# A change to a kernel

A Trainium2 kernel in Tile. Each change is traced through the code before it is run; then its result is given, and at the end why.

## The inputs

From the reference program:

~~~python
D_MODEL = 1024
BATCH = 1
SEQ = 128
DEPTH = 1
DEC_BATCH = 1
DEC_SEQ = 1024
PAST_LEN = 128
GRID_W = 64
MLA_HEADS = 8
Q_LORA = 384
KV_LORA = 256
QK_NOPE = 64
QK_ROPE = 32
V_DIM = 64
QK_SCALE = (QK_NOPE + QK_ROPE) ** -0.5
QBLK = 128
ROPE_BASE = 10000.0
HG_HEADS = 8
HG_DK = 64
HG_DV = 64
CHUNK = 16
D_FF = 2816
EPS = 1e-6
N_MOD = 9
MLA_W = MLA_HEADS * V_DIM
HG_KW = HG_HEADS * HG_DK
HG_W = HG_HEADS * HG_DV
IN_SPLITS = (Q_LORA, KV_LORA, QK_ROPE, HG_KW, HG_KW, HG_KW, HG_W, HG_W, D_MODEL, D_MODEL)
D_IN = Q_LORA + KV_LORA + QK_ROPE + 3 * HG_KW + 2 * HG_W + 2 * D_MODEL
kernel_name = "hybrid_mla_hgrn2_prefix_dit_step"
_drawn_inputs = setup_inputs
def setup_inputs(seed: int = 0) -> dict:
    key = jax.random.key(seed)
    ks = list(jax.random.split(key, 32))
    D = D_MODEL
    def nrm(shape, s=1.0):
        return s * jax.random.normal(ks.pop(), shape, jnp.float32)
    def gain(shape):
        return 1.0 + nrm(shape, 0.1)
    return {
        "x_prompt": nrm((BATCH, SEQ, D)),
        "x_sample": nrm((DEC_BATCH, DEC_SEQ, D)),
        "cache_ckv": nrm((DEC_BATCH, DEPTH, PAST_LEN, KV_LORA)),
        "cache_krope": nrm((DEC_BATCH, DEPTH, PAST_LEN, QK_ROPE)),
        "state_hgrn": nrm((DEC_BATCH, DEPTH, 2, HG_HEADS, HG_DK, HG_DV), 0.5),
        "c": nrm((DEC_BATCH, D)),
        "c_ctx": nrm((D,)),
        "w_ada": nrm((DEPTH, D, N_MOD * D), 0.5 * D ** -0.5),
        "b_ada": nrm((DEPTH, N_MOD * D), 0.01),
        "norm_g": gain((DEPTH, 3, D)),
        "ffn1_w1": nrm((DEPTH, D, D_FF), D ** -0.5),
        "ffn1_w3": nrm((DEPTH, D, D_FF), D ** -0.5),
        "ffn1_w2": nrm((DEPTH, D_FF, D), D_FF ** -0.5),
        "ffn2_w1": nrm((DEPTH, D, D_FF), D ** -0.5),
        "ffn2_w3": nrm((DEPTH, D, D_FF), D ** -0.5),
        "ffn2_w2": nrm((DEPTH, D_FF, D), D_FF ** -0.5),
        "w_in": nrm((DEPTH, D, D_IN), D ** -0.5),
        "q_norm_g": gain((DEPTH, Q_LORA)),
        "w_qb": nrm((DEPTH, Q_LORA, MLA_HEADS * (QK_NOPE + QK_ROPE)), Q_LORA ** -0.5),
        "kv_norm_g": gain((DEPTH, KV_LORA)),
        "w_kvb": nrm((DEPTH, KV_LORA, MLA_HEADS * (QK_NOPE + V_DIM)), KV_LORA ** -0.5),
        "w_up_attn": nrm((DEPTH, MLA_W, D), MLA_W ** -0.5),
        "hg_gamma": nrm((2, DEPTH + 1, HG_KW), 0.5),
        "hg_norm_g": gain((DEPTH, HG_DV)),
        "w_up_rec": nrm((DEPTH, HG_W, D), HG_W ** -0.5),
        "w_out": nrm((DEPTH, D, D), D ** -0.5),
        "final_g": gain((D,)),
    }
def setup_inputs(seed=0):
    import zlib
    import numpy as np
    out = dict(_drawn_inputs(seed))
    spreads = {}
    factors = {'cache_ckv': 8.0,
     'cache_krope': 8.0,
     'state_hgrn': 8.0,
     'b_ada': 2.716,
     'q_norm_g': 8.0,
     'w_qb': 2.747,
     'hg_norm_g': 5.551}
    for name, (base, spread) in spreads.items():
        noise = np.random.default_rng([zlib.crc32(name.encode()), seed]).standard_normal(out[name].shape)
        drawn = base * np.exp(spread * noise) if base else spread * noise
        out[name] = __import__('jax').numpy.asarray(drawn.astype(out[name].dtype))
    for name, factor in factors.items():
        out[name] = (out[name] * factor).astype(out[name].dtype)
    return out
~~~

## The kernel

This version passes the check below. Parts that the changes do not touch are left out, as marked.

~~~python
from contextlib import ExitStack
from functools import partial
from itertools import chain
import concourse.bass as bass
import concourse.tile as tile
from concourse import mybir
from concourse.bass import ts
F32 = mybir.dt.float32
F32R = mybir.dt.float32r
BF16 = mybir.dt.bfloat16
U8 = mybir.dt.uint8
AF = mybir.ActivationFunctionType
ALU = mybir.AluOpType
AX = mybir.AxisListType
PSUM = bass.MemoryType.PSUM
DRAM = bass.MemoryType.DRAM
P = 128
D = 1024
KT = D // P
TL = 1024
TC = 128
T = TL + TC
TW = T + 4
CW = 384
NCH = T // CW
FF = 2816
NF = FF // P
ORDER = (2, 0, 1)
FINAL = (768, 1152), (0, 512), (512, 768)
H = 8
EPS = 1e-6
SIDE = (1, 2, 3, 4, 5, 6, 7, 8)
QKS = 96.0 ** -0.5
LB_MIN = 1e-8
def segs(c):
    lo, hi = c * CW, (c + 1) * CW
    r = []
    if lo < TL:
        r.append((lo, min(hi, TL), 0))
    if hi > TL:
        r.append((max(lo, TL), hi, 1))
    return r
def weave(gens):
    gens = list(gens)
    while gens:
        for g in list(gens):
            try:
                yield next(g)
            except StopIteration:
                gens.remove(g)
class Trunk:
    def __init__(self, tc, a, o):
        self.tc, self.nc, self.a, self.o = tc, tc.nc, a, o
    def run(self):
        self.due = False
        nc, tc, a = self.nc, self.tc, self.a
        with ExitStack() as st:
            self.cp = st.enter_context(tc.tile_pool(name="cp", bufs=1))
            self.wp = st.enter_context(tc.tile_pool(name="wp", bufs=1))
            self.tp = st.enter_context(tc.tile_pool(name="tp", bufs=25))
            self.dp = st.enter_context(tc.tile_pool(name="dp", bufs=1, space=DRAM))
            self.consts()
            self.xs = self.dp.tile([KT, P, T], F32, name="xs")
            self.modt = self.cp.tile([P, 9, KT, 2], F32, name="modt")
            self.gs = self.cp.tile([P, 3, KT, 2], F32, name="gs")
# ... lines 66 to 70 left out
                self.ffn(0, 2, 1)
            self.mixer()
            with ExitStack() as s1:
                self.ffn_pools(s1)
                self.ffn(1, 8, 3)
    def start(self):
        nc, a, fp, pp = self.nc, self.a, self.fp, self.pp
        self.sc = fp.tile([P, KT, 32], F32, tag="adaw", bufs=2, name="sc")
        nc.vector.memset(self.sc, 0.0)
        nc.scalar.activation(self.sc[:, :, 0:2], self.cc, AF.Silu)
        pin = self.tc.keep_in_program_order
        wada = lambda k: fp.tile([P, T], F32, tag=("hh", "hl")[k % 2], bufs=4, name="wada")
        for _ in self.ada_pe(1, wada):
            pass
        raw = fp.tile([P, 2, KT, P], F32, tag="cb", bufs=1, name="raw0")
        self.x = [self.tt(F32, f"x{k}") for k in range(KT)]
        load = lambda k: nc.sync.dma_start(self.x[k][:, :T], a["xT"][k])
        nc.sync.dma_start(raw[:, 0], a["w13"][0, 0, 0])
        load(0)
        nc.sync.dma_start(raw[:, 1], a["w13"][0, 0, 1])
        for k in range(1, KT):
            load(k)
        w0 = self.hl(raw[:, 0], [P, KT, P], nc.vector)
        self.new_rs()
        self.alloc_h()
        ps = [
            {c: pp.tile([P, CW], F32, tag=t, bufs=3, name=t) for c in ORDER} for t in ("up", "dn")
        ]
        m0 = self.ada_pe(0, wada)
        for k in range(KT):
            for c in ORDER:
                self.split(c, k, 0, pin)
            if k == 0:
                ws = w0, self.hl(raw[:, 1], [P, KT, P], nc.vector, pin)
            for c in ORDER:
                self.stat_first(c, k, pin)
            if k == KT - 1:
                w1 = self.load_w(a["w13"][0, 1, 0], KT, P)
                for c in ORDER:
                    self.stat_end(c)
            for j, (wh, wl) in enumerate(ws):
                for c in ORDER:
                    cs = slice(c * CW, (c + 1) * CW)
                    term = wh[:, k], wl[:, k], self.xh[k][:, cs], self.xl[k][:, cs]
                    self.mm3(ps[j][c], [term], start=k == 0, stop=k == KT - 1)
            for _ in range((0, 0, 0, 1, 2, 2, 2, 1)[k]):
                next(m0)
        next(m0, None)
        self.pre = w1, self.load_w(a["w13"][0, 1, 1], KT, P, pin)
        self.shift(0)
        self.early = []
        for j in range(2):
            pb = pp.tile([P, 2], F32, tag="ps1", bufs=1, name="pb")
            for k in range(KT):
                nc.tensor.matmul(pb, raw[:, j, k], self.modt[:, 0, k], start=k == 0, stop=k == KT - 1)
            bias = self.cp.tile([P, 2], F32, tag="bias", bufs=6, name="bias")
            nc.vector.tensor_copy(bias, pb)
            self.early.append((ps[j], bias))
        self.cb = fp.tile([P, 2, D], F32, tag="cb", bufs=1, name="cb")
        nc.sync.dma_start(self.cb.rearrange("p s d -> p (s d)"), a["cr"].to_broadcast([P, 2 * D]))
        nc.scalar.activation(self.cb, self.cb, AF.Silu)
    def new_rs(self):
        self.rs = self.tt(F32, "rs")
    def tt(self, dt, name):
        return self.tp.tile([P, TW], dt, tag="T", name=name)
    def consts(self):
        nc, cp, a = self.nc, self.cp, self.a
        self.cc = cp.tile([P, KT, 2], F32, name="cc")
        nc.sync.dma_start(self.cc, a["cc"])
        self.vec = cp.tile([P, 126], F32, name="vec")
        nc.sync.dma_start(self.vec, a["vecs"])
        self.ident = cp.tile([P, P], F32, name="ident")
        nc.sync.dma_start(self.ident, a["ident"])
        self.mask = cp.tile([P, 5, P], U8, name="mask")
        mf = self.tt(F32, "maskf")[:, : 5 * P]
        nc.scalar.dma_start(mf, a["mask"])
        nc.vector.tensor_copy(self.mask.rearrange("p a b -> p (a b)"), mf)
        self.ones = cp.tile([P, P], F32, name="ones")
        nc.vector.memset(self.ones, 1.0 / D)
        self.onesb = cp.tile([P, P], F32, name="onesb")
# ... lines 151 to 153 left out
        self.onesq = cp.tile([P, P], F32, name="onesq")
        nc.vector.memset(self.onesq, 1.0 / 384)
        self.onesk = cp.tile([P, P], F32, name="onesk")
        nc.vector.memset(self.onesk, 1.0 / 256)
        self.epst = cp.tile([P, 1], F32, name="epst")
        nc.vector.memset(self.epst, EPS)
        self.bada = self.vec[:, 0:72].rearrange("p (m k) -> p m k", m=9)
        self.ng = self.vec[:, 72:96].rearrange("p (m k) -> p m k", m=3)
        self.fg = self.vec[:, 96:104]
        self.qg = self.vec[:, 104:107]
# ... lines 164 to 166 left out
        mx = cp.tile([P, 8], F32, name="lbmx")
        e0 = cp.tile([P, 8], F32, name="lbe0")
        e1 = cp.tile([P, 8], F32, name="lbe1")
# ... lines 170 to 176 left out
        self.lb = cp.tile([P, 8], F32, name="lb")
        self.lb1 = cp.tile([P, 8], F32, name="lb1")
        nc.vector.tensor_mul(self.lb, e0, mx)
        nc.vector.tensor_scalar(self.lb1, self.lb, -1.0, 1.0, ALU.mult, ALU.add)
        nc.vector.tensor_scalar(self.lb, self.lb, LB_MIN, None, ALU.max)
    def ffn_pools(self, st):
        tc = self.tc
        self.st = "st", 1
        self.fp = st.enter_context(tc.tile_pool(name="fp", bufs=1, reuse_waits="tile"))
        self.pp = st.enter_context(tc.tile_pool(name="pp", bufs=1, space=PSUM, reuse_waits="tile"))
    def hl(self, raw, shape, eng=None, pin=lambda i: i, pool=None):
        pool, bufs, x = (pool, 1, "x") if pool else (self.wp, 3, "")
        wh = pool.tile(shape, F32R, tag="wh" + x, bufs=bufs, name="wh")
        pin(self.nc.scalar.copy(wh, raw))
        wl = pool.tile(shape, F32R, tag="wl" + x, bufs=bufs, name="wl")
        pin((eng or self.nc.gpsimd).tensor_sub(wl, raw, wh))
        return wh, wl
    def load_w(self, src, kt, m, pin=lambda i: i, pool=None):
        raw = self.wp.tile([P, kt, m], F32, tag="raw", bufs=2, name="raw")
        self.nc.sync.dma_start(raw, src)
        return self.hl(raw, [P, kt, m], None, pin, pool)
    def ada_pe(self, m, buf):
        nc, a = self.nc, self.a
        ps = self.pp.tile([P, 256], F32, tag="ps1", bufs=1, name="adap")
        for k in range(KT):
            w = buf(k)[:, :D]
            nc.sync.dma_start(w, a["w_ada"][k * P : (k + 1) * P, m * D : (m + 1) * D])
            for g in range(4):
                nc.tensor.matmul(
                    ps[32 * g : 32 * g + 32, :],
                    self.sc[:, k, :],
                    w[:, 256 * g : 256 * g + 256],
                    start=(k == 0),
                    stop=(k == KT - 1),
                    tile_position=(0, 32 * g),
                    skip_group_check=True,
                )
            yield
        row = self.fp.tile([P, 256], F32, tag="hf", bufs=2, name="adar")
        nc.scalar.copy(row, ps)
        pt = self.pp.tile([P, 2, P], F32, tag="ps1", bufs=1, name="adat")
        for q in range(2):
            nc.tensor.transpose(pt[:, q, :], row[:, q * P : (q + 1) * P], self.ident)
        nc.vector.tensor_tensor(
            self.modt[:, m].rearrange("p (g q) j -> p q g j", q=2),
            pt.rearrange("p q (g r) -> p q g r", r=32)[:, :, :, 0:2],
            self.bada[:, m].rearrange("p (g q) -> p q g", q=2).unsqueeze(3).to_broadcast([P, 2, 4, 2]),
            ALU.add,
        )
        self.ada_end(m)
    def ada_dve(self, m):
        nc, fp = self.nc, self.fp
        HD = D // 2
        acc = fp.tile([P, 2, KT, 2], F32, tag="adac", bufs=2, name="adac")
        for k in range(KT):
            for hf in range(2):
                cs = slice(hf * HD, (hf + 1) * HD)
                w = fp.tile([P, HD], F32, tag="adaw", bufs=2, name="wada")
                nc.sync.dma_start(w, self.a["w_aT"][m - 2, k, :, cs])
                for s in range(2):
                    junk = fp.tile([P, HD], BF16, tag="junk", bufs=1, name="junk")
                    o = acc[:, hf, k, s : s + 1]
                    i = nc.vector.scalar_tensor_tensor(
                        junk, w, 1.0, self.cb[:, s, cs], ALU.mult, ALU.mult, accum_out=o
                    )
                    if s == 0:
# ... lines 243 to 245 left out
        nc.vector.tensor_tensor(
            self.modt[:, m],
            acc[:, 0],
            self.bada[:, m].unsqueeze(2).to_broadcast([P, KT, 2]),
            ALU.add,
        )
        self.ada_end(m)
    def ada_end(self, m):
        nc = self.nc
        if m in (2, 8):
            nc.vector.tensor_scalar(self.modt[:, m], self.modt[:, m], 0.5, None, ALU.mult)
        if m % 3 == 1:
            nc.vector.scalar_tensor_tensor(
                self.gs[:, m // 3],
                self.modt[:, m],
                1.0,
                self.ng[:, m // 3].unsqueeze(2).to_broadcast([P, KT, 2]),
                ALU.add,
                ALU.mult,
            )
    def alloc_h(self):
        hl = [(self.tt(F32R, f"xh{k}"), self.tt(F32R, f"xl{k}")) for k in range(KT)]
        self.xh, self.xl = zip(*hl)
    def new_h(self, i):
        self.alloc_h()
        self.shift(i)
    def shift(self, i):
        nc = self.nc
        for k in range(KT):
            sh = self.modt[:, 3 * i, k, :]
            nc.vector.tensor_copy(self.xh[k][:, T : T + 2], sh)
            nc.vector.tensor_sub(self.xl[k][:, T : T + 2], sh, self.xh[k][:, T : T + 2])
    def lnexp(self):
        self.tc.keep_in_program_order(self.nc.scalar.preload_act_table_set("natural_log_exp_and_others"))
    def rstd(self, r, ps, w=CW):
        nc = self.nc
        t = self.fp.tile([P, max(w, CW)], F32, tag="hf" if w <= CW else "sq", bufs=2 if w <= CW else 3, name="rt")[:, :w]
        nc.scalar.activation(r, ps, AF.Ln, bias=self.epst)
        nc.scalar.activation(r, r, AF.Exp, scale=-0.5)
        nc.vector.scalar_tensor_tensor(t, ps, EPS, r, ALU.add, ALU.mult)
        nc.vector.scalar_tensor_tensor(t, t, -0.5, r, ALU.mult, ALU.mult)
        nc.vector.scalar_tensor_tensor(r, t, 1.5, r, ALU.add, ALU.mult)
    def stat(self, c, k):
        nc = self.nc
        cs = slice(c * CW, (c + 1) * CW)
        xv, acc = self.x[k][:, cs], self.rs[:, cs]
        sq = acc if k == 0 else self.fp.tile([P, CW], F32, tag="hf", bufs=2, name="sq")
        if k % 4 == 3:
            nc.vector.tensor_mul(sq, xv, xv)
        else:
            nc.scalar.activation(sq, xv, AF.Square)
        if k:
            nc.gpsimd.tensor_add(acc, acc, sq)
    def stat_first(self, c, k, pin):
        nc = self.nc
        cs = slice(c * CW, (c + 1) * CW)
        xv, acc = self.x[k][:, cs], self.rs[:, cs]
        sq = acc if k == 0 else self.fp.tile([P, CW], F32, tag="hf" if c == 1 else "sl", bufs=2 if c == 1 else 3, name="sq")
        if c == 1:
            nc.gpsimd.tensor_mul(sq, xv, xv)
            if k:
                pin(nc.vector.tensor_add(acc, acc, sq))
        else:
            pin(nc.scalar.activation(sq, xv, AF.Square))
            if k:
                nc.gpsimd.tensor_add(acc, acc, sq)
    def stat_end(self, c):
        if c == ORDER[0]:
            self.lnexp()
        ps = self.pp.tile([P, CW], F32, tag=self.st[0], bufs=self.st[1], name="nps")
        self.nc.tensor.matmul(ps, self.ones, self.rs[:, c * CW : (c + 1) * CW], start=True, stop=True)
        self.rstd(self.rs[:, c * CW : (c + 1) * CW], ps)
    def split(self, c, k, i, pin=lambda i: i):
        nc = self.nc
        for lo, hi, s in segs(c):
            g = self.gs[:, i, k, s : s + 1]
            xv, hv = self.x[k][:, lo:hi], self.xh[k][:, lo:hi]
            pin(nc.scalar.activation(hv, xv, AF.Identity, scale=g))
            pin(nc.vector.scalar_tensor_tensor(self.xl[k][:, lo:hi], xv, g, hv, ALU.mult, ALU.subtract))
    def finish(self, lo, hi):
        nc = self.nc
        r = self.rs[:, lo:hi]
        for k in range(KT):
            xv, g = self.x[k][:, lo:hi], self.fg[:, k : k + 1]
            if k % (2 if lo == 0 else 4) == 1:
                nc.scalar.activation(xv, xv, AF.Identity, scale=g)
                nc.gpsimd.tensor_mul(xv, xv, r)
            else:
                nc.vector.scalar_tensor_tensor(xv, xv, g, r, ALU.mult, ALU.mult)
            nc.sync.dma_start(self.o["yT"][k][:, lo:hi], xv)
    def mm3(self, ps, terms, start=True, stop=True):
        nc = self.nc
        n = len(terms)
        for i, (wh, wl, xh, xl) in enumerate(terms):
            nc.tensor.matmul(ps, wh, xh, start=start and i == 0, stop=False)
            nc.tensor.matmul(ps, wh, xl, start=False, stop=False)
            nc.tensor.matmul(ps, wl, xh, start=False, stop=stop and i == n - 1)
    def dense(self, w, c, tag, bufs, m=P):
        g = self.dense_g(w, c, tag, bufs, m)
        while True:
            try:
                next(g)
            except StopIteration as e:
                return e.value
    def dense_g(self, w, c, tag, bufs, m=P):
        wh, wl = w
        n = CW + (2 if c == NCH - 1 else 0)
        ps = self.pp.tile([m, n], F32, tag=tag, bufs=bufs, name=tag)
        cs = slice(c * CW, c * CW + n)
# ... lines 355 to 362 left out
        if c == NCH - 1:
            self.bias = self.cp.tile([P, 2], F32, tag="bias", bufs=6, name="bias")
            self.nc.vector.tensor_copy(self.bias[:m], ps[:, CW : CW + 2])
        return ps
    def ffn_up(self, l, f):
        nc = self.nc
        hh = self.fp.tile([P, T], F32R, tag="hh", bufs=4, name="hh")
        hl = self.fp.tile([P, T], F32R, tag="hl", bufs=4, name="hl")
        start = l == 0 and f == 0
        pre = (None, None) if start else self.pre if l == 0 and f == 1 else None
        up = pre[0] if pre else self.load_w(self.a["w13"][l, f, 0], KT, P)
        sl = {}
        if start:
            early = {c: self.first(0, c) for c in range(NCH)}
        elif l == 0 and f == 1:
            early = {c: self.dense(up, c, "up", 3) for c in range(NCH)}
        else:
            early = {}
        for c in ORDER:
            ps = early.get(c) or self.dense(up, c, "up", 3)
            cs = slice(c * CW, (c + 1) * CW)
            s = self.fp.tile([P, CW], F32, tag="sl", bufs=3, name="sl")
# ... lines 385 to 389 left out
            self.tick()
        up = pre[1] if pre else self.load_w(self.a["w13"][l, f, 1], KT, P)
        for c in ORDER:
            cs = slice(c * CW, (c + 1) * CW)
            ps = self.first(1, c) if start else self.dense(up, c, "up", 3)
            hf = self.fp.tile([P, CW], F32, tag="hf", bufs=2, name="hf")
# ... lines 396 to 405 left out
    def first(self, j, c):
        ps, self.bias = self.early[j]
        return ps[c]
    def tick(self):
        for _ in range(self.rate):
            next(self.bg, None)
    def down(self, ws, hs, gm, c, m, tag="dn", bufs=3):
        nc = self.nc
        cs = slice(c * CW, (c + 1) * CW)
        ps = self.pp.tile([P, CW], F32, tag=tag, bufs=bufs, name=tag)
# ... lines 416 to 425 left out
    def down_group(self, w2, fs, hs, gm):
        ws = [self.load_w(w2[f], 1, D) for f in fs]
        for m in range(KT):
            for c in ORDER:
                self.down([(wh[:, 0, ts(m, P)], wl[:, 0, ts(m, P)]) for wh, wl in ws], hs, gm, c, m)
# ... lines 431 to 451 left out
    def down_final(self, ws, hs, gm):
        nc, fin = self.nc, lambda: None
        for lo, hi in FINAL:
# ... lines 455 to 457 left out
            def terms(m):
                w = [(wh[:, 0, ts(m, P)], wl[:, 0, ts(m, P)]) for wh, wl in ws]
                return [(wh, wl, hh[:, lo:hi], hl[:, lo:hi]) for (wh, wl), (hh, hl) in zip(w, hs)]
            if lo == FINAL[0][0]:
                for m in range(3):
                    early[m] = self.pp.tile([P, n], F32, tag="dn", bufs=3, name="dn")
                    self.mm3(early[m], terms(m)[:3], stop=False)
            for m in range(KT):
# ... lines 466 to 470 left out
                else:
                    ps = self.pp.tile([P, n], F32, tag="dn", bufs=3, name="dn")
# ... lines 473 to 479 left out
                sq = self.fp.tile([P, n], F32, tag="sq", bufs=3, name="sq") if m else acc
                nc.scalar.activation(sq, xv, AF.Square)
                if last and m > 3:
                    pend.append(sq)
                    if m == 4:
                        stat = self.pp.tile([P, n], F32, tag="up", bufs=3, name="nps")
# ... lines 486 to 498 left out
    def final(self, lo, hi):
        if lo == FINAL[0][0]:
            self.lnexp()
        acc = self.rs[:, lo:hi]
        stat = self.pp.tile([P, hi - lo], F32, tag="st", bufs=1, name="nps")
        self.nc.tensor.matmul(stat, self.ones, acc, start=True, stop=True)
        self.rstd(acc, stat, hi - lo)
        if lo == FINAL[0][0]:
            self.finish(lo, hi)
    def ffn(self, l, gm, nxt):
        w2 = self.a["w2"][l]
        pend = []
        for f in range(NF):
            pend.append((f, self.ffn_up(l, f)))
            if f % 2 and f < NF - 1 and len(pend) > 2:
                fs, hs = zip(*pend[:2])
                self.down_group(w2, fs, hs, gm)
                pend = pend[2:]
        fs, hs = zip(*pend)
        self.down_last(w2, fs, hs, gm, nxt)
    def mixer(self):
        nc, tc = self.nc, self.tc
        dram = lambda n, sh: self.dp.tile(sh, F32, name=n)
# ... lines 522 to 524 left out
        with ExitStack() as st:
            self.fp = st.enter_context(tc.tile_pool(name="hp", bufs=1, reuse_waits="tile"))
            self.pp = st.enter_context(tc.tile_pool(name="pp", bufs=1, space=PSUM, reuse_waits="tile"))
            self.st = "sm", 3
            self.hgrn()
        with ExitStack() as st:
            self.kp = self.fp = st.enter_context(tc.tile_pool(name="kp", bufs=1, reuse_waits="tile"))
            self.pp = st.enter_context(tc.tile_pool(name="pp", bufs=1, space=PSUM, reuse_waits="tile"))
# ... lines 533 to 536 left out
    def proj(self, w, c, t=None, m=P):
        return self.scaled(self.dense(w, c, "mm", self.mmb, m), c, t, m)
    def proj_g(self, w, c):
        ps = yield from self.dense_g(w, c, "mm", self.mmb)
        return self.scaled(ps, c, None, P)
    def scaled(self, ps, c, t, m):
        nc = self.nc
        if t is None:
            t = self.fp.tile([P, CW], F32, tag="t", bufs=3, name="t")
        nc.vector.tensor_mul(t[:m], ps[:, :CW], self.rs[:m, c * CW : (c + 1) * CW])
        return t
    def sigm(self, t, c):
        s = self.fp.tile([P, CW], F32, tag="sg", bufs=3, name="sg")
        for lo, hi, g in segs(c):
            v = slice(lo - c * CW, hi - c * CW)
            self.nc.scalar.activation(s[:, v], t[:, v], AF.Sigmoid, bias=self.bias[:, g : g + 1])
        return s
    def silu_to(self, out, t, s, c, off=0):
        for lo, hi, g in segs(c):
            v = slice(lo - c * CW, hi - c * CW)
            self.nc.vector.scalar_tensor_tensor(
                out[:, lo - off : hi - off], t[:, v], self.bias[:, g : g + 1], s[:, v], ALU.add, ALU.mult
            )
# ... lines 560 to 572 left out
    def proj_q(self, i, out):
        q = out["q"] = self.tt(F32, "q")
        w = self.load_w(self.a["w_in"][i], KT, P)
        for c in ORDER:
            t = yield from self.proj_g(w, c)
            self.silu_to(q, t, self.sigm(t, c), c)
            yield
    def proj_v(self, i, out):
        nc = self.nc
        V = out["V"] = self.tt(F32, "V")
        w = self.load_w(self.a["w_in"][i], KT, P)
        for c in ORDER:
# ... lines 585 to 588 left out
            pt = self.pp.tile([P, CW], F32, tag="sm", bufs=3, name="vt")
# ... lines 590 to 610 left out
    def proj_sg(self, j):
        w = self.load_w(self.a["w_in"][20 + j], KT, P)
        for c in ORDER:
            s = self.sigm((yield from self.proj_g(w, c)), c)
            self.nc.sync.dma_start(self.sg[j // KT, j % KT][:, c * CW : (c + 1) * CW], s)
            yield
    def hgrn(self):
        nc = self.nc
        self.mmb = 2
        f32 = lambda n, sh: self.fp.tile(sh, F32, name=n)
        A, B = slice(0, 64), slice(64, P)
# ... lines 622 to 636 left out
        def feed(h):
            p = h // 2
            r = [self.proj_f(5 * p + h % 2, h, heads[h])]
            if h % 2 == 0:
                r += [self.proj_q(5 * p + 2, pairs[p]), self.proj_v(5 * p + 3, pairs[p])]
            return r
        for _ in chain(*feed(0)):
            pass
        def scan_of(h):
            p = h // 2
            if h % 2 == 0:
                pairs[p]["o"] = self.tt(F32, "oT")
            d = heads[h]
            d.update(pairs[p])
            d["h"], d["QP"], d["As"] = h, self.tt(F32, "QP"), {}
            d["Gall"] = self.fp.tile([P, 9], F32, tag="Gall", bufs=2, name="Gall")
            return d
        def work_of(h):
            p = h // 2
            work = feed(h + 1) if h + 1 < H else []
            if h and h % 2 == 0:
                work = [self.proj_gate(5 * p - 1, p - 1, pairs[p - 1]["o"])] + work
            while len(work) < 4:
                work.append(sgs.pop())
            return chain(*work)
        d = scan_of(0)
        for _ in self.scan_pre(d, ORDER[0]):
# ... lines 664 to 683 left out
        for _ in self.proj_gate(19, 3, oT):
            pass
    def tmp(self, n, bufs=1, sh=(P, CW)):
        return self.fp.tile(list(sh), F32, tag=n, bufs=bufs, name=n)
    def scan_pre(self, d, b):
        nc = self.nc
        fs, q, QP, hh = d["f"], d["q"], d["QP"], d["h"] % 2
        A, B = slice(0, 64), slice(64, P)
        c0 = b * CW
        X, Y = self.XY
        tmp = self.tmp
        fv = fs[:, c0 : c0 + CW].rearrange("p (n e) -> p n e", e=8)
        R = tmp("R", 1, (P, 48, 8))
# ... lines 697 to 734 left out
    def scan_lev(self, d, b):
        nc = self.nc
        V, QP, hh, Gall = d["V"], d["QP"], d["h"] % 2, d["Gall"]
        A, B = slice(0, 64), slice(64, P)
        c0 = b * CW
        tmp = self.tmp
        if b == ORDER[0]:
            d["dS"] = self.fp.tile([P, 9, 64], F32, tag="dS", bufs=1, name="dS")
            S = d["S"] = self.fp.tile([P, 8, 64], F32, tag="S", bufs=1, name="S")
# ... lines 744 to 751 left out
        lv = lambda: self.pp.tile([P, 3, P], F32, tag="lv", bufs=3, name="lv")
# ... lines 753 to 759 left out
        def key_half(m):
            kr = self.kr[m][0]
            nc.scalar.copy(hm(kr, m)[A, :, 0], hm(KE, m)[A, :, 0])
            nc.scalar.copy(hm(kr, m)[B, :, 1], hm(KE, m)[B, :, 1])
# ... lines 764 to 793 left out
        pt = self.pp.tile([P, 3, P], F32, tag="sm", bufs=3, name="kt")
# ... lines 795 to 799 left out
        pd = self.pp.tile([P, 3, P], F32, tag="sm", bufs=3, name="dS")
# ... lines 801 to 804 left out
    def scan_out(self, d):
        nc = self.nc
        h, V, QP, Gall, S, dS = d["h"], d["V"], d["QP"], d["Gall"], d["S"], d["dS"]
        A, B = slice(0, 64), slice(64, P)
# ... lines 809 to 815 left out
        for b in ORDER:
            po = self.pp.tile([P, 3, P], F32, tag="sm", bufs=3, name="po")
# ... lines 818 to 826 left out
    def rec_norm(self, c, oT, sq):
        nc = self.nc
        cs = slice(c * CW, (c + 1) * CW)
        ps = self.pp.tile([P, CW], F32, tag="sm", bufs=3, name="ops")
        nc.tensor.matmul(ps, self.onesb, sq[:, cs], start=True, stop=True)
        self.rstd(sq[:, cs], ps)
        nc.vector.scalar_tensor_tensor(oT[:, cs], oT[:, cs], self.hg, sq[:, cs], ALU.mult, ALU.mult)
    def attn(self):
        nc, a, tc = self.nc, self.a, self.tc
        self.mmb = 3
        A, R, R1 = slice(0, 64), slice(64, 96), slice(64, 97)
        f32 = lambda n, sh, dt=F32: self.fp.tile(sh, dt, name=n)
        self.lnexp()
        for tag, n in (("mx", 2), ("av", 2), ("tr", 1)):
            self.pp.tile([P, 512], F32, tag=tag, bufs=n, name=tag)
# ... lines 842 to 844 left out
        with tc.tile_pool(name="np", bufs=1, reuse_waits="tile") as self.fp:
            rope = self.tt(F32, "rope")[:, :TL]
            nc.sync.dma_start(rope, a["rope"])
            krf = self.fp.tile([96, 2, P], F32, name="krf")
            cst = self.fp.tile([P, T], F32, tag="nt", bufs=2, name="cst")[:, : 2 * P]
            cst = cst.rearrange("p (a b) -> p a b", a=2)
            nc.sync.dma_start(cst, a["ckvT"])
            krs = [f32("krh", [P, T], F32R), f32("krl", [P, T], F32R)]
            nc.vector.memset(krs[0][96:97].bitcast(F32), 1.0)
            nc.vector.memset(krs[1][96:97].bitcast(F32), 0.0)
            nc.sync.dma_start(krf[R, 0], a["krT"])
            nc.vector.tensor_copy(krs[0][R, TL:T], krf[R, 0])
            nc.vector.tensor_sub(krs[1][R, TL:T], krf[R, 0], krs[0][R, TL:T])
            for i in range(2):
                nc.scalar.copy(ck[i][0][:, TL:T], cst[:, i])
                nc.gpsimd.tensor_sub(ck[i][1][:, TL:T], cst[:, i], ck[i][0][:, TL:T])
            def put_k(i, c, t):
                for lo, hi, g in segs(c):
                    v = t[:, lo - c * CW : hi - c * CW]
                    if g:
                        nc.vector.tensor_copy(ckc[:, i], v)
                    else:
                        nc.scalar.copy(ck[i][0][:, lo:hi], v)
                        nc.gpsimd.tensor_sub(ck[i][1][:, lo:hi], v, ck[i][0][:, lo:hi])
            def put_q(i, c, t):
                cs = slice(c * CW, (c + 1) * CW)
                nc.scalar.copy(qn[i][0][:, cs], t)
                nc.gpsimd.tensor_sub(qn[i][1][:, cs], t, qn[i][0][:, cs])
            k0, k1, k2 = self.normed(39, 2, self.onesk, self.kg, put_k)
            r0, r1, r2 = self.rope_key(rope, krs, krf, ktc)
# ... lines 875 to 880 left out
            for u in qu:
                next(u)
                next(prev, None)
                prev = u
            nc.sync.dma_start(self.o["ckv"], ckc)
            nc.sync.dma_start(self.o["kr"], krf[R, 1])
            KT_ = [(self.tt(F32R, f"kth{i}"), self.tt(F32R, f"ktl{i}")) for i in range(4)]
            for i in range(4):
                for v in range(2):
                    (nc.vector.tensor_copy if (i + v) % 2 else nc.scalar.copy)(KT_[i][v][R1, :T], krs[v][R1])
            for _ in self.keys(0, ck, ckc, KT_[0:2], ktc[0:2], kv[0], ("mm", 3)):
                pass
            next(prev, None)
        with tc.tile_pool(name="ap", bufs=1, reuse_waits="tile") as self.fp:
            self.heads(qn, ck, ckc, KT_, ktc, rope, kv[1])
    def heads(self, qn, ck, ckc, KT_, ktc, rope, w0):
        nc = self.nc
        Q = [(self.tt(F32R, f"qh{i}"), self.tt(F32R, f"ql{i}")) for i in range(2)]
        Vs = [[self.tt(F32R, f"V{i}{g}") for g in range(3)] for i in range(2)]
        Vs = [[t[:, :T].rearrange("p (t a d) -> p t a d", t=3, a=6) for t in v] for v in Vs]
        qc, vc = {}, {}
        kset = lambda h: KT_[h % 4]
        vset = lambda h: Vs[h // 2 % 2]
        def keys(p):
            m = 2 * p % 4
            return self.keys(p, ck, ckc, KT_[m : m + 2], ktc[m : m + 2])
        queries = lambda h: self.queries(h, qn, rope, Q[h % 2], qc)
        values = lambda p: self.values(p, ck, ckc, Vs[p % 2], vc)
        rowmax = lambda h, j: self.rowmax(Q[h % 2], kset(h), j)
        ctx = lambda h: self.head_ctx(h, qc[h], ktc[h % 4], vc[h // 2])
        mm = "mm", 3
        q0, q1 = [self.queries(h, qn, rope, Q[h], qc, mm) for h in range(2)]
        v0 = self.values(0, ck, ckc, Vs[0], vc, w0)
        for _ in weave([v0, q0]):
            pass
        for _, ql in Q:
            nc.gpsimd.memset(ql[96:97, :TL].bitcast(F32), 0.0)
        for t in Vs[0] + Vs[1]:
            nc.gpsimd.memset(t[:, :, 1].bitcast(F32), 1.0)
            nc.gpsimd.memset(t[:, :, 4].bitcast(F32), 0.0)
        for _ in weave([rowmax(0, 0), q1]):
            pass
        self.pend, self.mo = [], [None] * 8
        pre = self.preload()
        for h in range(H):
# ... lines 926 to 929 left out
            side = [
                [] if last or not h else [queries(h + 1)],
                ([(values if odd else keys)(p + 1)] if more else []) + [ctx(h)],
            ]
            for j in range(2):
                rm = rowmax(h, 1) if not j else iter(()) if last else rowmax(h + 1, 0)
                sd = weave(side[j])
                for t, _ in enumerate(self.block(h, j, Q[h % 2], kset(h), vset(h))):
                    next(rm, None)
                    if t in SIDE:
                        next(sd, None)
                    if not more and (h, j) != (6, 0):
                        next(pre, None)
                for _ in chain(rm, sd):
                    pass
        for _ in pre:
            pass
        while self.pend:
            self.av()
    def normed(self, i0, n, ones, gain, put):
# ... lines 950 to 952 left out
        def unit(c):
            tt = self.fp.tile([P, T], F32, tag="nt", bufs=2, name="nt")
            sq = self.fp.tile([P, 2, CW], F32, tag="nsq", bufs=2, name="nsq")
            for i in range(n):
# ... lines 957 to 960 left out
                for lo, hi, g in segs(c):
                    v = t[:, lo - c * CW : hi - c * CW]
                    nc.vector.tensor_scalar(v, v, bias[i][:, g : g + 1], None, ALU.add)
                nc.scalar.activation(sq[:, min(i, 1)], t, AF.Square)
                if i:
                    nc.gpsimd.tensor_add(sq[:, 0], sq[:, 0], sq[:, 1])
            yield
            ps = self.pp.tile([P, CW], F32, tag="mx", bufs=2, name="nps")
# ... lines 969 to 971 left out
            for i in range(n):
                t = tt[:, ts(i, CW)]
                nc.vector.scalar_tensor_tensor(t, t, gain[:, i : i + 1], r, ALU.mult, ALU.mult)
                put(i, c, t)
            yield
        return [unit(c) for c in ORDER]
    def rope_key(self, rope, krs, krf, ktc):
        nc = self.nc
        A, R = slice(0, 64), slice(64, 96)
        w = self.load_w(self.a["w_kr"], KT, 64)
        bias = {}
        def unit(c):
            t = self.proj(w, c, self.fp.tile([64, CW], F32, tag="krt", bufs=1, name="krt"), 64)
            if c == NCH - 1:
                bias[0] = self.bias
            for lo, hi, g in segs(c):
                v = t[:, lo - c * CW : hi - c * CW]
                nc.vector.tensor_scalar(v, v, bias[0][A, g : g + 1], None, ALU.add)
                if g:
                    nc.vector.tensor_copy(krf[R, 1], v[0:32])
# ... lines 992 to 994 left out
                u = self.kp.tile([P, 2, CW], F32, tag="u", bufs=2, name="u")[R, :, : hi - lo]
# ... lines 996 to 998 left out
                nc.scalar.copy(krs[0][R, lo:hi], u[:, 0])
                nc.gpsimd.tensor_sub(krs[1][R, lo:hi], u[:, 0], krs[0][R, lo:hi])
            yield
        return [unit(c) for c in ORDER]
    def preload(self):
        nc = self.nc
        for k in (4, 5, 6, 7, 0, 1, 2):
            th, tl = self.mo[k] = self.tt(F32R, "oh"), self.tt(F32R, "ol")
            src = self.oat[k] if k < 4 else self.orec[k - 4]
            for c in range(NCH):
                cs = slice(c * CW, (c + 1) * CW)
                raw = self.fp.tile([P, CW], F32, tag="vt", bufs=2, name="oraw")
                nc.sync.dma_start(raw, src[:, cs])
                nc.scalar.copy(th[:, cs], raw)
                nc.vector.tensor_sub(tl[:, cs], raw, th[:, cs])
                yield
    def put_oat(self, h, r, cs, ob):
        nc = self.nc
        if h < 6:
            nc.sync.dma_start(self.oat[h // 2][r, cs], ob)
            return
        if self.mo[3] is None:
            self.mo[3] = self.tt(F32R, "oh"), self.tt(F32R, "ol")
        th, tl = self.mo[3]
        nc.scalar.copy(th[r, cs], ob)
        nc.gpsimd.tensor_sub(tl[r, cs], ob, th[r, cs])
    def load_kv(self, src):
        raw = self.wp.tile([P, 2, P], F32, tag="raw", bufs=2, name="raw")
        self.nc.sync.dma_start(raw, src)
        return raw, *self.hl(raw, [P, 2, P])
    def load_kv0(self):
        nc, a = self.nc, self.a
        kv = "p (v k m) -> p v k m"
        raw = self.wp.tile([P, 512], F32, tag="raw", bufs=2, name="rkv").rearrange(kv, v=2, k=2)
        for v, n in enumerate(("w_kn", "w_v")):
            nc.sync.dma_start(raw[:, v], a[n][0])
        t = self.wp.tile([P, 1024], F32R, tag="raw", bufs=2, name="wkv")
        wh, wl = [t[:, ts(i, 512)].rearrange(kv, v=2, k=2) for i in range(2)]
        nc.scalar.copy(wh, raw)
        nc.gpsimd.tensor_sub(wl, raw, wh)
        return [(raw[:, v], wh[:, v], wl[:, v]) for v in range(2)]
    def values(self, p, ck, ckc, V, vc, w=None, tag=("mx", 2)):
        nc = self.nc
        raw, wh, wl = w or self.load_kv(self.a["w_v"][p])
        Vc = self.fp.tile([P, P], F32, tag="vc", bufs=2, name="vc")
        ps = self.pp.tile([P, P], F32, tag=tag[0], bufs=tag[1], name="vps")
        for i in range(2):
            nc.tensor.matmul(ps, ckc[:, i], raw[:, i], start=(i == 0), stop=(i == 1))
        nc.scalar.copy(Vc, ps)
        vc[p] = Vc
        for c in range(NCH):
            cs = slice(c * CW, (c + 1) * CW)
            ps = self.pp.tile([P, CW], F32, tag=tag[0], bufs=tag[1], name="vps")
            self.mm3(ps, [(wh[:, i], wl[:, i], ck[i][0][:, cs], ck[i][1][:, cs]) for i in range(2)])
            vt = self.fp.tile([P, CW], F32, tag="vt", bufs=2, name="vt")
            nc.scalar.copy(vt, ps)
            yield
            pt = self.pp.tile([P, CW], F32, tag=tag[0], bufs=tag[1], name="vpt")
# ... lines 1057 to 1062 left out
    def keys(self, p, ck, ckc, KT_, ktc, w=None, tag=("mx", 2)):
        nc = self.nc
        raw, wh, wl = w or self.load_kv(self.a["w_kn"][p])
        A = slice(0, 64)
        for c in range(NCH):
            cs = slice(c * CW, (c + 1) * CW)
            ps = self.pp.tile([P, CW], F32, tag=tag[0], bufs=tag[1], name="kps")
# ... lines 1070 to 1075 left out
        ps = self.pp.tile([P, P], F32, tag=tag[0], bufs=tag[1], name="kps")
        for i in range(2):
            nc.tensor.matmul(ps, raw[:, i], ckc[:, i], start=(i == 0), stop=(i == 1))
        for i in range(2):
            nc.scalar.copy(ktc[i][A], ps[64 * i : 64 * i + 64])
        yield
    def queries(self, h, qn, rope, q, qcs, tag=("mx", 2)):
        nc = self.nc
        A, R = slice(0, 64), slice(64, 96)
        w = self.load_w(self.a["w_qb"][h], 3, P)
        qc = self.fp.tile([96, P], F32, tag="qc", bufs=2, name="qc")
# ... lines 1087 to 1089 left out
        def post():
            lo, hi, u = pend.pop(0)
            nc.scalar.copy(qh[R, lo:hi], u)
            nc.gpsimd.tensor_sub(ql[R, lo:hi], u, qh[R, lo:hi])
        for c in ORDER:
            cs = slice(c * CW, (c + 1) * CW)
            ps = self.pp.tile([P, CW], F32, tag=tag[0], bufs=tag[1], name="qps")
            self.mm3(ps, [(w[0][:, i], w[1][:, i], qn[i][0][:, cs], qn[i][1][:, cs]) for i in range(3)])
            for lo, hi, g in segs(c):
# ... lines 1099 to 1104 left out
                u = self.kp.tile([P, 2, CW], F32, tag="u", bufs=2, name="u")[:, :, : hi - lo]
                nc.vector.tensor_mul(u[R, 0], ps[R, v], rope[R, lo:hi])
                nc.vector.tensor_mul(u[R, 1], ps[96:P, v], rope[96:P, lo:hi])
                nc.vector.tensor_add(u[R, 0], u[R, 0], u[R, 1])
                pend.append((lo, hi, u[R, 0]))
            if len(pend) > 1:
                post()
# ... lines 1112 to 1114 left out
    def rowmax(self, q, kt, j):
        nc = self.nc
        mx = self.fp.tile([P, 4, 3], F32, tag="mx3", bufs=2, name="mx3")
        for qi in range(4):
            qs = ts(4 * j + qi, P)
            for c in range(NCH):
                ps = self.pp.tile([P, CW], F32, tag="mx", bufs=2, name="mps")
# ... lines 1122 to 1124 left out
        m4 = self.fp.tile([P, 4], F32, tag="m4", bufs=2, name="m4")
        nc.vector.tensor_reduce(m4, mx, AX.X, ALU.max)
        pt = self.pp.tile([1, 512], F32, tag="tr", bufs=1, name="mtr")
# ... lines 1128 to 1131 left out
    def av(self):
# ... lines 1133 to 1142 left out
        A, B = (slice(0, 64), slice(64, P)) if o == 0 else (slice(64, P), slice(0, 64))
        ob = self.fp.tile([P, 512], F32, tag="ob", bufs=1, name="ob")
        r = self.fp.tile([P, 512], F32, tag="rc", bufs=1, name="rc")
        nc.scalar.activation(r[A], po[B], AF.Ln)
        nc.scalar.activation(r[A], r[A], AF.Exp, scale=-1.0)
        nc.vector.scalar_tensor_tensor(ob[A], po[B], -1.0, r[A], ALU.mult, ALU.mult)
        nc.vector.tensor_mul(r[A], po[A], r[A])
        nc.vector.scalar_tensor_tensor(ob[A], ob[A], 2.0, r[A], ALU.add, ALU.mult)
        self.put_oat(h, A, ts(j, 512), ob[A])
    def block(self, h, j, q, kt, V):
        nc = self.nc
        qh, ql = q
        R = slice(0, 97)
        qs = ts(j, 512)
        po = self.pp.tile([P, 512], F32, tag="av", bufs=2, name="po")
        for t in range(9):
            ks = ts(t, P)
            ps = self.pp.tile([P, 512], F32, tag="mm", bufs=self.mmb, name="sps")
            nc.tensor.matmul(ps, kt[0][R, ks], qh[R, qs], start=True, stop=False)
            nc.tensor.matmul(ps, kt[1][R, ks], qh[R, qs], start=False, stop=False)
            nc.tensor.matmul(ps, kt[0][R, ks], ql[R, qs], start=False, stop=True)
            e = self.fp.tile([P, 512], F32, tag="e", bufs=2, name="e")
            nc.scalar.activation(e, ps, AF.Exp, scale=QKS)
            ehl = self.fp.tile([P, 1024], F32R, tag="ehl", bufs=4, name="ehl")
            eh, el = ehl[:, 0:512], ehl[:, 512:1024]
            nc.scalar.copy(eh, e)
            eng = nc.vector if t % 3 == 2 else nc.gpsimd
            eng.tensor_sub(el, e, eh)
            self.pend.append((h, j, t, po, V, eh, el))
            if len(self.pend) > 2:
                self.av()
            yield
    def head_ctx(self, h, qc, ktc, Vc):
        nc = self.nc
        r = slice(64 * (h % 2), 64 * (h % 2) + 64)
        ps = self.pp.tile([P, P], F32, tag="tr", bufs=1, name="sps")
        nc.tensor.matmul(ps, qc, ktc, start=True, stop=True)
        sm = lambda t: self.fp.tile([P, 1], F32, tag=t, bufs=1, name=t)
        nm, sums = sm("nm"), sm("sums")
        Pt = self.fp.tile([P, P], F32, tag="pc", bufs=1, name="pc")
        nc.vector.tensor_reduce(nm, ps, AX.X, ALU.max, negate=True)
        nc.scalar.activation(Pt, ps, AF.Exp, bias=nm, accum_out=sums)
        nc.vector.reciprocal(sums, sums)
        nc.vector.tensor_scalar(Pt, Pt, sums, None, ALU.mult)
        yield
        pt = self.pp.tile([P, P], F32, tag="tr", bufs=1, name="ptc")
# ... lines 1189 to 1191 left out
        po = self.pp.tile([64, P], F32, tag="tr", bufs=1, name="poc")
# ... lines 1193 to 1196 left out
    def merge(self):
# ... lines 1198 to 1200 left out
        for k in range(KT):
            t = self.tt(F32, f"x{k}")
            nc.sync.dma_start(t[:, :T], self.xs[k])
            self.x.append(t)
        def up(m):
            mh = self.fp.tile([P, T], F32R, tag="hh", bufs=4, name="mh")
            ml = self.fp.tile([P, T], F32R, tag="hl", bufs=4, name="ml")
            wh, wl = self.load_w(a["w_up"][m], KT, P)
            for c in ORDER:
                cs = slice(c * CW, (c + 1) * CW)
                mt = []
                for i in (1, 0):
                    g = self.fp.tile([P, CW], F32, tag="sl", bufs=3, name="g")
                    nc.sync.dma_start(g, self.sg[i, m][:, cs])
                    ps = self.pp.tile([P, CW], F32, tag="up", bufs=3, name="ups")
                    self.mm3(ps, [(wh[:, k], wl[:, k], hl[k][0][:, cs], hl[k][1][:, cs]) for k in range(4 * i, 4 * i + 4)])
                    t = self.fp.tile([P, CW], F32, tag="hf", bufs=2, name="mt")
                    nc.vector.tensor_mul(t, ps, g)
                    mt.append(t)
                nc.gpsimd.tensor_add(mt[0], mt[0], mt[1])
                nc.scalar.copy(mh[:, cs], mt[0])
                nc.gpsimd.tensor_sub(ml[:, cs], mt[0], mh[:, cs])
            return mh, ml
        pend = []
        wo = a["w_out"]
        for m in range(KT):
            pend.append((m, up(m)))
            if m % 2 and m < KT - 1 and len(pend) > 2:
                fs, hs = zip(*pend[:2])
                self.down_group(wo, fs, hs, 5)
# ... lines 1231 to 1233 left out
def layout(inp):
    import numpy as np
    f = lambda n: np.asarray(inp[n])
    tiles = lambda w: np.ascontiguousarray(
        w.reshape(w.shape[0] // P, P, -1, P).transpose(2, 1, 0, 3)
    )
    cols = lambda v: v.reshape(-1, P).T
    a = {}
    a["xT"] = np.concatenate([f("x_sample")[0].T, f("x_prompt")[0].T], 1).reshape(KT, P, T)
    a["cc"] = np.stack([cols(f("c")[0]), cols(f("c_ctx"))], 2)
    gam = f("hg_gamma").reshape(2, 2, H, 64)
    a["vecs"] = np.concatenate(
        [
            cols(f("b_ada")[0]),
            cols(f("norm_g")[0].reshape(-1)),
            cols(f("final_g")),
            cols(f("q_norm_g")[0]),
            cols(f("kv_norm_g")[0]),
            np.concatenate([f("hg_norm_g")[0]] * 2)[:, None],
            gam[:, 0].transpose(0, 2, 1).reshape(P, H),
            gam[:, 1].transpose(0, 2, 1).reshape(P, H),
        ],
        1,
    )
    a["w_ada"] = f("w_ada")[0][:, : 2 * D]
    a["w_aT"] = f("w_ada")[0][:, 2 * D :].T.reshape(7, KT, P, D)
    a["cr"] = np.concatenate([f("c")[0], f("c_ctx")]).reshape(1, 2 * D)
    a["w13"] = np.stack(
        [np.stack([tiles(f(f"ffn{l}_w1")[0]), tiles(f(f"ffn{l}_w3")[0])], 1) for l in (1, 2)]
    )
    a["w2"] = np.stack([f(f"ffn{l}_w2")[0].reshape(NF, P, 1, D) for l in (1, 2)])
    wi = f("w_in")[0]
    o = np.cumsum([0, 384, 256, 32, 512, 512, 512, 512, 512, 1024, 1024])
    qc, kvc, kr, hq, hff, hfb, hi, hgt, ga, gr = [wi[:, o[i] : o[i + 1]] for i in range(10)]
    sl = lambda w, i, n: w[:, i * n : (i + 1) * n]
    ws = []
    for p in range(4):
# ... lines 1271 to 1275 left out
    swap = np.concatenate([swap, 16 + swap])
    a["w_kr"] = np.concatenate([kr, kr[:, swap]], 1).reshape(KT, P, 64).transpose(1, 0, 2)
    wq = f("w_qb")[0].reshape(384, H, 96)
    wq = np.concatenate([wq, wq[:, :, 64:][:, :, swap]], 2)
    a["w_qb"] = wq.reshape(3, P, H, P).transpose(2, 1, 0, 3)
    wk = f("w_kvb")[0].reshape(2, P, H, 2, 64)
    a["w_kn"] = wk[:, :, :, 0].reshape(2, P, 4, P).transpose(2, 1, 0, 3)
    a["w_v"] = wk[:, :, :, 1].reshape(2, P, 4, P).transpose(2, 1, 0, 3)
    a["w_up"] = tiles(np.concatenate([f("w_up_attn")[0], f("w_up_rec")[0]], 0))
    a["w_out"] = f("w_out")[0].reshape(KT, P, 1, D)
    a["ckvT"] = f("cache_ckv")[0, 0].T.reshape(2, P, P).transpose(1, 0, 2)
    a["krT"] = f("cache_krope")[0, 0].T
    a["state"] = f("state_hgrn")[0, 0].transpose(1, 0, 2, 3)
# ... lines 1289 to 1292 left out
def rope_table():
    import numpy as np
    inv = (10000.0 ** (-np.arange(8, dtype=np.float32) / 8)).astype(np.float32)
    t = np.arange(TL)
    out = np.zeros((P, TL), np.float32)
    for h, pos in enumerate((t // 64, t % 64)):
        ang = (pos[None, :].astype(np.float32) * inv[:, None]).astype(np.float32)
        c, s = np.cos(ang), np.sin(ang)
        out[16 * h : 16 * h + 16] = np.concatenate([c, c])
        out[32 + 16 * h : 48 + 16 * h] = np.concatenate([-s, s])
    out[64:] = out[:64]
    return out
def mask_table():
    import numpy as np
    s, t = np.arange(P)[:, None], np.arange(P)[None, :]
    same = lambda b: s // b == t // b
    m = [same(8) & (s <= t), same(8) & (s >= t)]
    m += [same(2 * b) & ~same(b) for b in (8, 16, 32)]
    return np.concatenate(m, 1).astype(np.float32)
_OUTS = {
# ... lines 1313 to 1317 left out
def kernel(**inputs):
# ... lines 1319 to 1323 left out
    a = {
        n: nc.dram_tensor(f"in_{n}", v.shape, mybir.dt.from_np(v.dtype), kind="ExternalInput").ap()
        for n, v in arrays.items()
    }
    o = {n: nc.dram_tensor(f"out_{n}", s, F32, kind="ExternalOutput").ap() for n, s in _OUTS.items()}
# ... lines 1329 to 1331 left out
    g = {n: np.asarray(r.results[0][f"out_{n}"]) for n in _OUTS}
    y = np.ascontiguousarray(g["yT"].reshape(D, T).T)
    c = np.ascontiguousarray
    return (
        y[None, TL:],
        y[None, :TL],
        c(g["ckv"].transpose(2, 1, 0).reshape(1, 1, TC, 256)),
        c(g["kr"].T[None, None]),
        c(g["st"].reshape(H, 2, 64, 64).transpose(1, 0, 2, 3)[None, None]),
    )
~~~

## The check

Each version is built for the chip and then run in the instruction-level simulator with its race detector on. The run must end, and the outputs must be finite and agree with the reference within bounds. A version can fail by a data race, a semaphore race, a deadlock, NaN or inf, wrong values, a read of memory that it has not written, or a refusal by the build. The simulator fills memory that was never written with NaN and refuses most reads of bytes that still belong to an earlier tile. Tile gives a tile its slot at its first write; tiles of one tag take their slots in the order in which the code first writes them, while other ready work may be reordered; a deadlock over slots is found when the kernel is built.

## Change 1, to the kernel above

~~~diff
--- before.py
+++ after.py
@@ -80,24 +80,31 @@
         nc.scalar.activation(self.sc[:, :, 0:2], self.cc, AF.Silu)
         pin = self.tc.keep_in_program_order
         wada = lambda k: fp.tile([P, T], F32, tag=("hh", "hl")[k % 2], bufs=4, name="wada")
-        for _ in self.ada_pe(1, wada):
-            pass
         raw = fp.tile([P, 2, KT, P], F32, tag="cb", bufs=1, name="raw0")
         self.x = [self.tt(F32, f"x{k}") for k in range(KT)]
-        load = lambda k: nc.sync.dma_start(self.x[k][:, :T], a["xT"][k])
-        nc.sync.dma_start(raw[:, 0], a["w13"][0, 0, 0])
-        load(0)
-        nc.sync.dma_start(raw[:, 1], a["w13"][0, 0, 1])
-        for k in range(1, KT):
-            load(k)
+        blk = []
+        for k in range(KT):
+            blk.append(wada(k)[:, :D].rearrange("p (k c) -> p k c", k=KT))
+            nc.sync.dma_start(blk[k], a["w_a1"][k])
+            if k == 0:
+                nc.sync.dma_start(raw[:, 0], a["w13"][0, 0, 0])
+            nc.sync.dma_start(self.x[k][:, :T], a["xT"][k])
+            if k == 0:
+                nc.sync.dma_start(raw[:, 1], a["w13"][0, 0, 1])
         w0 = self.hl(raw[:, 0], [P, KT, P], nc.vector)
         self.new_rs()
         self.alloc_h()
         ps = [
             {c: pp.tile([P, CW], F32, tag=t, bufs=3, name=t) for c in ORDER} for t in ("up", "dn")
         ]
-        m0 = self.ada_pe(0, wada)
+        m0 = self.ada_pe(wada)
         for k in range(KT):
+            pb = pp.tile([P, 2], F32, tag="ps1", bufs=1, name="m1")
+            for i in range(KT):
+                nc.tensor.matmul(pb, blk[k][:, i], self.sc[:, i, 0:2], start=i == 0, stop=i == KT - 1)
+            m1 = self.modt[:, 1, k]
+            pin(nc.vector.tensor_scalar(m1, pb, self.bada[:, 1, k : k + 1], None, ALU.add))
+            pin(nc.vector.tensor_scalar(self.gs[:, 0, k], m1, 1.0, self.ng[:, 0, k : k + 1], ALU.add, ALU.mult))
             for c in ORDER:
                 self.split(c, k, 0, pin)
             if k == 0:
@@ -195,12 +202,12 @@
         raw = self.wp.tile([P, kt, m], F32, tag="raw", bufs=2, name="raw")
         self.nc.sync.dma_start(raw, src)
         return self.hl(raw, [P, kt, m], None, pin, pool)
-    def ada_pe(self, m, buf):
-        nc, a = self.nc, self.a
+    def ada_pe(self, buf):
+        nc, a, m = self.nc, self.a, 0
         ps = self.pp.tile([P, 256], F32, tag="ps1", bufs=1, name="adap")
         for k in range(KT):
             w = buf(k)[:, :D]
-            nc.sync.dma_start(w, a["w_ada"][k * P : (k + 1) * P, m * D : (m + 1) * D])
+            nc.sync.dma_start(w, a["w_a0"][k * P : (k + 1) * P])
             for g in range(4):
                 nc.tensor.matmul(
                     ps[32 * g : 32 * g + 32, :],
@@ -1255,7 +1262,8 @@
         ],
         1,
     )
-    a["w_ada"] = f("w_ada")[0][:, : 2 * D]
+    a["w_a0"] = f("w_ada")[0][:, :D]
+    a["w_a1"] = f("w_ada")[0][:, D : 2 * D].reshape(KT, P, KT, P).transpose(2, 1, 0, 3)
     a["w_aT"] = f("w_ada")[0][:, 2 * D :].T.reshape(7, KT, P, D)
     a["cr"] = np.concatenate([f("c")[0], f("c_ctx")]).reshape(1, 2 * D)
     a["w13"] = np.stack(
~~~

### Trace

1. The diff, hunk by hunk.
 - `start`, first part: the run of `ada_pe(1, wada)` goes. Eight `wada(k)` tiles (tags "hh" and "hl", 4 slots each) now receive `a["w_a1"][k]`, interleaved with the `x` and `raw` loads.
 - `start`, loop: for each k, `pb` of tag "ps1" (`bufs=1`) takes eight matmuls. Two pinned vector instructions then write `self.modt[:, 1, k]` and `self.gs[:, 0, k]`.
 - `ada_pe(self, buf)`: m is fixed at 0, and the source becomes `a["w_a0"][k * P : (k + 1) * P]`.
 - `layout`: `w_ada` is replaced by `w_a0` and `w_a1`.

2. Layout and shapes. `w_ada[:, D:2D].reshape(KT, P, KT, P)` has axes (i, p, k, c); `.transpose(2, 1, 0, 3)` gives (k, p, i, c). So `w_a1[k]` is [128, 8, 128], and `blk[k]` is `[:, :D]` viewed as "p (k c)", also [128, 8, 128]. The matmul `blk[k][:, i], self.sc[:, i, 0:2]` contracts over p within block i and gives 128 output columns of block k by 2 streams. This matches `modt[:, 1, k]`, which is [128, 2]. `w_a0` is 1024 by 1024, and rows k·128 onward give [128, 1024], the shape of `w`. The sum over i is the whole product, so shapes and values agree.

3. Operand legality. `pb` is [P, 2] fp32, 8 bytes in one bank, written by TensorE with start at i == 0. `tensor_scalar(m1, pb, self.bada[:, 1, k : k + 1], ...)` has one PSUM tensor input and an SBUF pointer scalar. The Trainium skill's PSUM page allows VectorE one PSUM tensor input, so this is legal. `gs[:, 0, k]` = (m1 + 1)·ng matches what `ada_end` computed for m = 1. For m = 0 `ada_end` does nothing, and no other effect of the removed call is lost. `sc` is written by memset and Silu before these reads.

4. Is `gs[:, 0, k]` written before `split` reads it? The writes precede `self.split(c, k, 0, pin)` in the same trip, and Tile tracks that dependency. The read is covered.

5. Slots of "hh" and "hl". `blk[0..7]` fills all eight. The generator later asks for eight more, the first at k = 3, after `blk[0]` to `blk[3]` have had their matmuls. Could rounds 4 to 7 starve? If slots come from whichever is free, round 4 can take round 0's slot once its matmuls finish, so this tag alone does not prove a cycle.

6. Slot of "ps1", run by hand. It has one slot.
 - k = 0, 1, 2: `pb` is written by eight matmuls, read by the pinned `tensor_scalar`, and is then done. The count tuple gives 0 calls of `next(m0)`.
 - k = 3: `pb` is used the same way. After the `mm3` calls, one `next(m0)` starts the generator. `ps = self.pp.tile([P, 256], F32, tag="ps1", bufs=1, name="adap")` gets its first write from round 0 of its matmuls, so adap now holds the slot.
 - k = 4: a new `pb` of "ps1" is written at the top of the trip. In code, adap still has rounds 1 to 7 ahead, plus `nc.scalar.copy(row, ps)`. The counts 0,0,0,1,2,2,2,1 sum to 8, so all eight rounds are issued by the end of k = 7, and the copy comes only in `next(m0, None)` after the loop.

 So the order of first writes in "ps1" is m1(0), m1(1), m1(2), m1(3), adap, m1(4), m1(5), m1(6), m1(7), adat. Tile m1(4) cannot take the slot until adap is released, and that requires the copy to `row`.

7. Can the scheduler escape by moving adap's remaining rounds and the copy ahead of m1(4)? Rounds 1 to 7 need only `sc` and the `wada` tiles. By step 5 they may well be possible. The question moves to the copy and its destination.

8. The destination is `row = self.fp.tile([P, 256], F32, tag="hf", bufs=2, name="adar")`. Which "hf" tiles come before it in code?
 - `stat_first` with c == 1 uses `tag="hf"`, `bufs=2` for k = 1 to 7, seven tiles.
 - `stat_end` at k = 7 calls `rstd`, whose `rt` with w = 384 is also "hf", three tiles.

 All ten are first written before `row`, because tiles of one tag are first written in code order.

9. Do those ten depend on m1(4)? `sq` of k = 4 is read by `pin(nc.vector.tensor_add(acc, acc, sq))`. That is pinned on VectorE after the pinned `tensor_scalar(m1, pb, ...)` of the same trip, which reads m1(4). So `sq`(4) stays occupied until m1(4) has been written and read. `sq`(5) takes the second "hf" slot and is held by its own pinned add. `sq`(6) then finds no slot, and `sq`(7), the three `rt` tiles and `row` all queue behind it.
 A second route reaches the same point. `rt` needs `nps`, the matmul over `self.rs`. For c = 2 and 0 `rs` takes the k = 4 square from `pin(nc.scalar.activation(sq, xv, AF.Square))`, pinned on ScalarE after `split`'s activation with `scale=g`. That g is `gs[:, 0, 4, ...]`, again a product of m1(4).

10. The circle:
 - m1(4)'s matmuls wait for adap's slot.
 - adap's release waits for the copy into `row`.
 - `row` waits its turn in "hf" behind `sq`(6), `sq`(7) and the three `rt`.
 - Those wait for the pinned add of k = 4.
 - That add waits for the pinned `tensor_scalar` that reads m1(4).

 Reordering of free work does not break it. One link is a single slot, one is the write order of "hf", one is its two slots being held, and the rest are data edges or pinned order.

11. The passing version for comparison. There the first `ada_pe(1, ...)` is run to its end before the loop, and inside the loop only the m = 0 generator uses "ps1". adap is therefore followed only by adat, after its copy. The inserted `pb` in trips 4 to 7 is what closes the circle.

12. Remaining places. The later `pb` of name "pb" in `shift`'s neighbourhood comes after adat and is in order. `raw` keeps tag "cb" and is written before `hl` reads it. The part of `run` left out does not bear on the tags above.

13. Weighing. Values, shapes and operands close. The fault is a circular wait over the single "ps1" slot and the two "hf" slots, met on every schedule from k = 4. Deadlock over slots is found at the build, before any output could be wrong. The forecast is a deadlock.

Verdict before the run: it deadlocks (chance of passing: 4 in 100).

### Result

The version deadlocked.

~~~text
DeadlockException: Deadlock detected!
Tile cb_673 (needed by I-674, InstDMACopy from kernel.py::137) is waiting for a slot of tag 'cb' (without tag= or offset=, a tile's tag is its name) of pool 'fp' (bufs=1); all of that tag's slots are held by raw0_115.
Tile wada_692 (needed by I-693, InstDMACopy from kernel.py::242) is waiting for a slot of tag 'adaw' of pool 'fp' (bufs=2); all of that tag's slots are held by sc_112, wada_683.
Tile up_743 (needed by I-744, InstMatmult from kernel.py::347) is waiting for a slot of tag 'up' (without tag= or offset=, a tile's tag is its name) of pool 'pp' (bufs=3); all of that tag's slots are held by up_171, up_172, up_173.
Tile raw_1072 (needed by I-1073, InstDMACopy from kernel.py::203) is waiting for a slot of tag 'raw' (without tag= or offset=, a tile's tag is its name) of pool 'wp' (bufs=2); all of that tag's slots are held by raw_629, raw_961.
Tile sq_507 (needed by I-508, InstTensorTensor from kernel.py::312) is waiting for a slot of tag 'hf' of pool 'fp' (bufs=2); all of that tag's slots are held by sq_391, sq_449.
Tile m1_366 (needed by I-367, InstMatmult from kernel.py::104) is waiting for a slot of tag 'ps1' of pool 'pp' (bufs=1); all of that tag's slots are held by adap_359.
If the tiles on a line above must be live at the same time, raise bufs= for their tag or give some of them another tag.
  line 1337, in kernel: with tile.TileContext(nc) as tc:
~~~

## Trying a fix

Steps 6 to 10 found it: m1_366 waits for adap_359's only "ps1" slot, while sq_391 and sq_449 hold "hf" against sq_507, ahead of `row`. The m1 tiles need a bank outside adap's span; "st" is free until `stat_end`, and PSUM has no ninth bank.

~~~diff
--- before.py
+++ after.py
@@ -100,5 +100,5 @@
         m0 = self.ada_pe(wada)
         for k in range(KT):
-            pb = pp.tile([P, 2], F32, tag="ps1", bufs=1, name="m1")
+            pb = pp.tile([P, 2], F32, tag="st", bufs=1, name="m1")
             for i in range(KT):
                 nc.tensor.matmul(pb, blk[k][:, i], self.sc[:, i, 0:2], start=i == 0, stop=i == KT - 1)
~~~

In "st" the eight m1 tiles follow one another, each released by its pinned `tensor_scalar`; the three `nps` tiles come after m1(7). The "ps1" order is then adap, adat, pb. The bank total stays 3 + 3 + 1 + 1 = 8. The later `wada` tiles wait for matmuls of `blk` or of earlier rounds, and those of `blk` no longer wait for adap. The remaining risk is a numeric or ordering fault that the build stop hid, and it looks small. Chance of passing: 89 in 100.

The patched version passed the check.

The run confirms that moving the m1 tiles to "st" breaks the circle for the check; it did not reach a chip. The patch cures the fault and keeps the change whole: the m1 products stay in the loop. It gives up a free "st" bank: `nps` in `stat_end` now queues behind the m1 tiles, though its data already waits for them. No other printed place shows the same slip.

## Why change 1 failed

The rule on order is given with the check: tiles of one tag are first written in code order, and other ready work may move. Beside it, a single slot passes on only after its holder's last use. Before the change, `for _ in self.ada_pe(1, wada)` stood ahead of the loop. The loop's `adap` held "ps1" across the same trips, but no "ps1" tile came between it and its copy into `row`.

On a chip. The build stops while the instructions are being ordered, so no program exists and nothing reaches a chip.

The trace in hindsight. The forecast of the trace was right. Step 9 decided it: it tied the k = 4 square, through the pinned add, to `pb` of the same trip, after steps 6 and 8 had set the "ps1" and "hf" orders.

The counts hold: 0+0+0+1+2+2+2+1 = 8 rounds, with the copy on the ninth `next`; seven squares plus three `rt` make ten "hf" tiles before `row`.

Step 11 is false in "followed only by adat": two "ps1" tiles named `pb` also follow, in `for j in range(2)`, after adat, as step 12 itself partly says. The finding stands.

Step 5 left open "Could rounds 4 to 7 starve?". The messages show no such starvation in the failed build: no line names a tile that waits for a slot of "hh" or "hl". The patched version keeps all eight `blk` tiles and all eight rounds, and it built and passed. Step 12 rests partly on the left-out lines of `run`.

To carry over. When a change adds a tile of a tag whose slots may all be held by earlier tiles, as here by a generator's tile across several trips, find the last use that releases each holder. Check whether that use waits for the added tile, be it through data, through pinned order or, as here, through its destination's place in the queue of another tag.
